# A change to a kernel

A Trainium2 kernel in raw Bass. Each change is traced through the code before it is run; then its result is given, and at the end why.

## The inputs

From the reference program:

~~~python
D_MODEL = 1024
BATCH = 1
SEQ = 256
DEPTH = 2
MLA_HEADS = 8
MLA_NOPE = 64
MLA_ROPE = 32
MLA_V = 64
MLA_Q_RANK = 384
MLA_KV_RANK = 256
DIFF_HEADS = 4
DIFF_HD = 64
DIFF_VD = 2 * DIFF_HD
CONV_CH = 512
CONV_K = 31
D_FF = 2816
FFN_CONV_K = 3
ROPE_THETA = 10000.0
Q_BLOCK = 128
NORM_EPS = 1e-6
N_BRANCH = 3
N_MOD = 6
DIFF_Q_COLS = DIFF_HEADS * 2 * DIFF_HD
DIFF_V_COLS = DIFF_HEADS * DIFF_VD
CONV_COLS = 2 * CONV_CH
GATE_COLS = N_BRANCH * D_MODEL
IN_SIZES = (MLA_Q_RANK, MLA_KV_RANK, MLA_ROPE, DIFF_Q_COLS, DIFF_Q_COLS, DIFF_V_COLS, CONV_COLS, GATE_COLS)
IN_COLS = sum(IN_SIZES)
kernel_name = 'hybrid_mla_diffattn_conformer_convffn_adaln'
~~~

The reference program's inputs, by name, type and shape:

~~~text
x: float32 [1, 256, 1024]
c: float32 [1, 1024]
positions: int32 [1, 256]
ada_w: float32 [2, 1024, 6144]
ada_b: float32 [2, 6144]
norm1_g: float32 [2, 1024]
w_in: float32 [2, 1024, 6304]
q_norm_g: float32 [2, 384]
w_uq: float32 [2, 384, 768]
kv_norm_g: float32 [2, 256]
w_ukv: float32 [2, 256, 1024]
w_out_mla: float32 [2, 512, 1024]
diff_lambda: float32 [2, 4, 64]
diff_subln_g: float32 [2, 128]
w_out_diff: float32 [2, 512, 1024]
conv_dw_w: float32 [2, 31, 512]
conv_dw_b: float32 [2, 512]
conv_ln_g: float32 [2, 512]
conv_ln_b: float32 [2, 512]
w_out_conv: float32 [2, 512, 1024]
w_o: float32 [2, 1024, 1024]
norm2_g: float32 [2, 1024]
w_up: float32 [2, 1024, 5632]
ffn_conv_w: float32 [2, 3, 5632]
ffn_conv_b: float32 [2, 5632]
w_down: float32 [2, 2816, 1024]
final_g: float32 [1024]
~~~

## The kernel

This version passes the check below. Parts that the changes do not touch are left out, as marked.

~~~python
import math
from contextlib import ExitStack
import concourse.bass as bass
import numpy as np
from concourse import mybir
F32 = mybir.dt.float32
F32R = mybir.dt.float32r
BF16 = mybir.dt.bfloat16
I32 = mybir.dt.int32
ALU = mybir.AluOpType
ACT = mybir.ActivationFunctionType
AX = mybir.AxisListType
P = 128
LAYERS, D, T = 2, 1024, 256
DT = D // P
HEADS_M, NOPE, ROPE, QR, KVR = 8, 64, 32, 384, 256
QT, KVT = QR // P, KVR // P
HEADS_D, HD = 4, 64
CONV_CH, TAPS = 512, 31
CT = CONV_CH // P
FF, FTAPS = 2816, 3
FT = FF // P
EPS = 1e-6
SCALE_M = 1.0 / math.sqrt(NOPE + ROPE)
SCALE_D = 1.0 / math.sqrt(HD)
# ... lines 26 to 40 left out
CHUNKS = DOWN + FT // 2
RAW = 4
# ... lines 43 to 48 stand in the diff
           "TM3A", "TM3B"]
OB_USES = ["V0", "PD0", "V1", "PD1", "PD2", "PD3", "PM0", "PM1", "PM2", "PM3"]
# ... lines 51 to 53 left out
SCORES_AT = {6: "D0", 8: "D1", 11: "D2", 13: "D3", 16: "M0", 21: "M1", 26: "M2", 31: "M3"}
# ... lines 55 to 62 left out
ADA_PART = 4
ADA_PARTS = [2, 3, 4, 5]
ADA_ONCE, ADA_GAP, ADA_CHUNKS = 8, 12, 16
ADA_STEPS = [1, 4, 7, 10, 14, 18, 23, 27, 31, 33, 35, 37] + [None] * 4
# ... lines 67 to 73 stand in the diff
SUM_LOADS = [59, 60, 61, 62, 70, 71, 71, 72, 73, 74, 74, 75]
SUM_BUF = [1, 2, 3, 0] * 3
SUM_REDUCE_AT = {69: 0, 72: 1, 74: 2}
def ada_loads(l, a):
# ... lines 78 to 80 left out
    return l * 9 + (a + 1 if a < ADA_GAP else 13 + late)
# ... lines 82 to 92 stand in the diff
ROWS_B = TAPS * CT
V_FW = V_CW + ROWS_B
V_LAM = V_FW + FTAPS * 2 * FT
NV = V_LAM + 2
C_ID, C_RD, C_INV, C_LAM = 0, 128, 256, 258
C_MASK = C_LAM + 2 * LAYERS
NC_CONST = C_MASK + 384
# ... lines 100 to 102 left out
def constants():
    c = np.zeros((P, NC_CONST), np.float32)
    c[:, C_ID:C_ID + P] = np.eye(P)
    for base in (0, HD):
# ... lines 107 to 116 left out
    for l in range(LAYERS):
        init = 0.8 - 0.6 * math.exp(-0.3 * l)
# ... lines 119 to 127 stand in the diff
    if MLA <= n < OUTS and (n - MLA) % 5 == 0:
# ... lines 129 to 151 left out
        self.eng, self.sem, self.n, self.base = eng, sem, 0, 0
    def link(self, ins, behind=0):
        ins.then_inc(self.sem, 1)
        self.n += 1
        self.eng.wait_ge(self.sem, self.base + self.n - behind)
def trunk_kernel(nc, x, c, positions, ada_w, ada_b, norm1_g, w_in, q_norm_g, w_uq, kv_norm_g, w_ukv, w_out_mla,
# ... lines 158 to 160 left out
    with stack:
        def sb(name, shape, dt=F32, where=stack):
            return where.enter_context(nc.sbuf_tensor(name, shape, dt))
        def bank(name):
            return stack.enter_context(nc.psum_tensor(name, [P, 512], F32))
        def sem(name):
            return stack.enter_context(nc.semaphore(name))
        xT = sb("xT", [P, DT, T])
        xn = sb("xn", [P, DT, T])
        buf = sb("buf", [P, DT, T])
        hH = sb("hH", [P, DT, T], F32R)
        hL = sb("hL", [P, DT, T], F32R)
# ... lines 173 to 178 left out
        ada_rows = sb("ada_rows", [P, 512])
        c_col = sb("c_col", [P, DT, 32])
        halves = sb("halves", [P, 2])
        cst = sb("cst", [P, C_MASK])
        maskb = sb("maskb", [P, 384], BF16)
        identb = sb("identb", [P, P], BF16)
        ones = sb("ones", [P, P])
        eps = sb("eps", [P, 1])
        half_pi = sb("half_pi", [P, 1])
        touch = sb("touch", [P, 1])
        vec_all = sb("vec_all", [P, LAYERS, NV])
        vec = sb("vec", [P, NV])
        fin_g = sb("fin_g", [P, DT])
        c_act = sb("c_act", [P, 3, DT])
        mod = sb("mod", [P, 6 * DT])
        gs = sb("gs", [P, 2, DT])
        lamb = sb("lamb", [P, 2, LAYERS])
        sub_g = sb("sub_g", [P, 1])
        lam_now = sb("lam_now", [P, 1])
        half_b = sb("half_b", [P, CT])
        cos = sb("cos", [P, 2, T])
        sin = sb("sin", [P, 2, T])
        turnM = cos[:, 1, :]
        rdev = sb("rdev", [P, 512])
        ident = cst[:, C_ID:C_ID + P]
# ... lines 204 to 206 left out
        first = ExitStack()
        rows = sb("rows", [P, 9, P], F32, first)
        lam_in = sb("lam_in", [P, LAYERS, 4, HD], F32, first)
        lam_p = sb("lam_p", [P, LAYERS, 2, HD], F32, first)
        lam_s = sb("lam_s", [P, LAYERS, 2], F32, first)
        mask = sb("mask", [P, 384], F32, first)
# ... lines 213 to 219 stand in the diff
        oBH = sb("oBH", [P, HEADS_D, T], F32R, mix)
# ... lines 221 to 262 left out
        sums = [ups[:, i:i + 2, :, :].rearrange("p a k t -> p (a k t)") for i in (0, 2)]
# ... lines 264 to 268 left out
        PB = [bank("PB0"), bank("PB1")]
        SC = [bank("SC0"), bank("SC1")]
        TR = bank("TR")
        OB = bank("OB")
        ST = bank("ST")
        MI = bank("MI")
        DN = [SC[0], SC[1], TR, OB]
        OUT = [PB, SC]
        s_cst, s_mask, s_x, s_pos, s_lam, s_vec = sem("cst_in"), sem("mask_in"), sem("x_in"), sem("pos_in"), sem("lam_in_s"), sem("vec_in")
# ... lines 278 to 280 left out
        pb_full, pb_read = sem("pb_full"), [sem("pb_read0"), sem("pb_read1")]
        tr_full, tr_read = sem("tr_full"), sem("tr_read")
        ob_full, ob_read = sem("ob_full"), sem("ob_read")
        st_full, st_read = sem("st_full"), sem("st_read")
        mi_full, mi_read = sem("mi_full"), sem("mi_read")
        sc_full, e_ready = sem("sc_full"), sem("e_ready")
# ... lines 287 to 293 stand in the diff
        x_ready, sq_ready, xn_ready, h_hi, h_lo = sem("x_ready"), sem("sq_ready"), sem("xn_ready"), sem("h_hi"), sem("h_lo")
        lat_y, lat_hi, lat_lo = sem("lat_y"), sem("lat_hi"), sem("lat_lo")
        roped, nb_ready, w_ready = sem("roped"), sem("nb_ready"), sem("w_ready")
        o_hi, sub_y, sub_hi, sub_lo = sem("o_hi"), sem("sub_y"), sem("sub_hi"), sem("sub_lo")
        conv_done, cen_ready, cen_sq, ln_y, ln_t, ln_u, ln_hi, ln_lo = (
            sem(n) for n in ("conv_done", "centred", "centred_sq", "ln_y", "ln_t", "ln_u", "ln_hi", "ln_lo"))
# ... lines 300 to 303 left out
        down_done, s_silu, s_cvec, s_abs, touched = (
            sem(n) for n in ("down_done", "silu_c", "c_in", "abs_made", "touched"))
# ... lines 306 to 308 left out
        vectors = [(V_ADAB, 0, by_rows(ada_b)), (V_N1, 0, by_rows(norm1_g)), (V_N2, 0, by_rows(norm2_g)),
# ... lines 310 to 312 left out
                   (0, 1, conv_dw_w.rearrange("l k (c p) -> (k c) l p", p=P)),
# ... lines 314 to 322 stand in the diff
            sp.sem_inc(down_used, RAW)
            for s in (*pb_read, ob_read, tr_read, st_read, e_ready, gy_ready, touched):
                sp.sem_inc(s, FREE)
# ... lines 326 to 333 left out
            def load(l, n, r=0):
                s = n % RAW
                if n < RAW:
                    sp.wait_ge(down_used, RAW + l * (FT // 2) + n - RAW + 1)
                elif n - RAW >= DOWN:
                    sp.wait_ge(down_used, RAW + l * (FT // 2) + n - RAW - DOWN + 1)
                else:
                    where, count = last_use(n - RAW)
                    if where == "pb":
                        sp.wait_ge(pb_full, l * PB_USES + count + 4 * r)
                    else:
                        sp.wait_ge(ob_full, l * len(OB_USES) + count)
                if n < LAT + 2:
                    src = in_v[l, :, :, n * 256:(n + 1) * 256]
                elif n == LAT + 2:
                    src = in_v[l, :, :, 512:512 + P + 2 * ROPE]
                elif n < MLA:
                    i, what = divmod(n - DIFF, 5)
                    col = (COL_DQ, COL_DK, COL_DV, COL_CONV_G, COL_CONV_A)[what] + 256 * i
                    src = in_v[l, :, :, col:col + 256]
                elif n < OUTS:
                    p, what = divmod(n - MLA, 5)
                    g = gate_of(n)
                    if what == 0:
                        src = uq_v[l, :, :, 256 * p:256 * (p + 1)]
                    elif what == 2:
                        src = ukv_v[l, :, :, 256 * p:256 * (p + 1)]
                    else:
                        src = in_v[l, :, :, COL_GATE + 256 * g:COL_GATE + 256 * (g + 1)]
                elif n < WO:
                    b, half = divmod(n - OUTS, 2)
                    src = outs_v[b][l, :, :, 512 * half:512 * (half + 1)]
                elif n < UP:
                    src = wo_v[l, :, :, 256 * (n - WO):256 * (n - WO + 1)]
                elif n < DOWN:
                    i, b = divmod(n - UP, 2)
                    src = up_v[l, :, :, bass.ds(r * 512 + (i * 256 + b * FF), 256)]
                else:
                    src = down_v[l, :, 2 * (n - DOWN):2 * (n - DOWN) + 2, :]
                k, w = src.shape[-2], src.shape[-1]
# ... lines 374 to 384 stand in the diff
                else:
                    src = ada_v[:, (LAYERS - 1) * DT + 2 * i:(LAYERS - 1) * DT + 2 * i + 2,
                                1024 * part:1024 * (part + 1)]
                b = ADA_BUF[a]
                sp.dma_start(ada[b][:, :, :], src).then_inc(ada_in[b], 16)
# ... lines 390 to 407 stand in the diff
                sp.dma_start(ada[at][:, :, :],
                             ada_v[:, (LAYERS - 1) * DT + 2 * i:(LAYERS - 1) * DT + 2 * i + 2,
                                   1024 * part:1024 * (part + 1)]).then_inc(ada_in[at], 16)
            def ada_behind(l, n):
# ... lines 412 to 422 left out
                if n < 2:
                    if l > 0:
                        for i in ((0,), (1, 2, 3))[n]:
# ... lines 426 to 432 stand in the diff
                        load(l, UP + j, r)
                for n in range(UP + 4 * UP_LOOPS, CHUNKS):
                    load(l, n)
                    ada_behind(l, n)
            for a in range(2):
                sp.wait_ge(out_ready[a], 2)
                sp.dma_start(out[0, a * P:(a + 1) * P, :],
                             xn[:, 4 * a:4 * a + 4, :].rearrange("p k t -> p (k t)")).then_inc(s_out, 16)
            sp.wait_ge(s_out, 32)
        @block.gpsimd
        def _(pool):
# ... lines 444 to 452 stand in the diff
            link(pool.tensor_scalar(ang[:, 0, :], turns[:, 0, :], cst[:, C_INV:C_INV + 1], None, ALU.mult))
            link(pool.tensor_scalar(turns[:, :, :], ang[:, :, :], 1.0 / (2 * math.pi), ROUND, ALU.mult, ALU.add))
# ... lines 455 to 464 stand in the diff
                ins = pool.tensor_tensor(buf[:, 0, :], buf[:, 0, :], buf[:, k, :], ALU.add)
# ... lines 466 to 469 left out
        def _(act):
# ... lines 471 to 484 stand in the diff
            def ada_evict_at(l, n):
# ... lines 486 to 488 left out
                if q == 1:
                    if l < LAYERS - 1:
# ... lines 491 to 498 stand in the diff
                        act.wait_ge(x_ready, l * DT + k + 1)
                    elif k % 2 == 0:
# ... lines 501 to 516 stand in the diff
                act.activation(wH[s][:, 0:size], raw[s][:, 0:size], ACT.Copy).then_inc(w_hi, 1)
            def full(l, u, r=0):
                act.wait_ge(pb_full, l * PB_USES + u + 1 + 4 * r)
                return PB[u % 2]
            def st_done(l, use):
                act.wait_ge(st_full, l * len(ST_USES) + ST_USES.index(use) + 1)
# ... lines 523 to 532 stand in the diff
            def exps(l, use):
# ... lines 534 to 539 left out
                ins.then_inc(e_ready, 1)
# ... lines 541 to 546 stand in the diff
                    m = 1 if n == 2 else 2
# ... lines 548 to 632 left out
            def up_step(l, n, r=0):
# ... lines 634 to 643 left out
                for t in range(2):
                    col = b * FT + 2 * i + t
                    ins = act.activation(dst[:, t, :], pb[:, t * T:(t + 1) * T], ACT.Identity,
                                         bias=vec[:, bass.ds(V_FB + col + 4 * r, 1)],
                                         scale=vec[:, bass.ds(V_FW + 2 * 2 * FT + col + 4 * r, 1)])
# ... lines 649 to 651 left out
                if b == 1:
# ... lines 653 to 665 stand in the diff
                        for u in range(2):
# ... lines 667 to 700 left out
        def _(dve):
# ... lines 702 to 716 left out
            dve.tensor_scalar_mul(c_col[:, :, 0], c_act[:, 2, :], 0.5).then_inc(s_silu, 1)
            for b in range(4):
                dve.wait_ge(s_xtr, b + 1)
                dve.tensor_copy(xT[:, 2 * b:2 * b + 2, :].rearrange("p k t -> p (k t)"), DN[b][:, :]).then_inc(x_ready, 2)
            def ada_end(part, order, source):
# ... lines 722 to 740 stand in the diff
                dve.tensor_tensor(wL[s][:, 0:size], raw[s][:, 0:size], wH[s][:, 0:size].bitcast(F32),
# ... lines 742 to 747 stand in the diff
                for k in range(DT + 2):
                    if k < DT:
                        dve.scalar_tensor_tensor(xn[:, k, :], xT[:, k, :], gs[:, which, k:k + 1], rdev[:, 0:T], ALU.mult,
                                                 ALU.mult).then_inc(xn_ready, 1)
                    if k >= 2:
                        j = k - 2
                        dve.wait_ge(h_hi, l * 2 * DT + which * DT + j + 1)
                        dve.scalar_tensor_tensor(hL[:, j, :], xn[:, j, :], mod[:, 3 * which * DT + j:3 * which * DT + j + 1],
                                                 hH[:, j, :].bitcast(F32), ALU.add, ALU.subtract).then_inc(h_lo, 1)
# ... lines 757 to 813 left out
            def taps(pair, k0, k1):
                for k in range(TAPS - 1 - k0, TAPS - 1 - k1, -1):
                    for t in (2 * pair, 2 * pair + 1):
# ... lines 817 to 821 left out
                        else:
                            link(ins, behind=1)
# ... lines 824 to 829 stand in the diff
                if n in (DIFF + 4, DIFF + 9):
                    i = (n - DIFF) // 5
                    u = PB_DIFF + 4 * i + 3
                    dve.wait_ge(pb_read[0], FREE + l * (PB_USES // 2) + (u - 1) // 2 + 1)
                    dve.wait_ge(pb_full, l * PB_USES + u + 1)
# ... lines 835 to 942 left out
            def ada_sums(l, n):
                steps = [b for b in range(len(SUM_STEPS)) if SUM_STEPS[b] == n]
                ends = [j for at, j in SUM_REDUCE_AT.items() if at + 1 == n]
                if not steps + ends:
# ... lines 947 to 953 stand in the diff
                    for b in steps:
                        part, i = divmod(b, ADA_PART)
                        acc = sums[part % 2]
                        dve.wait_ge(ada_in[SUM_BUF[b]], 16 * sum_loads(b))
                        for k in range(2):
# ... lines 959 to 965 stand in the diff
                                ins = dve.scalar_tensor_tensor(acc, w, c, acc, ALU.mult, ALU.add)
                            ins.then_inc(ada_sum, 1)
            def up_step(l, n, r=0):
# ... lines 969 to 991 left out
                if b == 1:
                    dve.wait_ge(g_hi, l * (FT // 2) + i + 1 + 2 * r)
                    dve.tensor_tensor(flat(gL[:, bass.ds(2 * i + 4 * r, 2), :]), flat(gy[:, :, :]),
# ... lines 995 to 1001 stand in the diff
                    dve.wait_ge(down_done, l * 3 + k // 2 + 1)
                dve.scalar_tensor_tensor(xT[:, k, :], DN[k // 2][:, (k % 2) * T:(k % 2 + 1) * T],
# ... lines 1004 to 1026 stand in the diff
                    low(l, n + 2)
                    ada_work(l, n)
                    u = PB_WO + n - WO
                    dve.wait_ge(pb_full, l * PB_USES + u + 1)
# ... lines 1031 to 1034 left out
                    ins.then_inc(pb_read[u % 2], 1)
                norm(l, 1)
# ... lines 1037 to 1048 stand in the diff
                for n in range(DOWN, CHUNKS):
                    ada_sums(l, n)
# ... lines 1051 to 1054 left out
                if l < LAYERS - 1:
                    for k in range(DT):
# ... lines 1057 to 1063 stand in the diff
                    for j in (k - 1, k):
                        dve.wait_ge(x_ready, LAYERS * DT + j + 1)
                        dve.tensor_scalar(fin[:, j, :], xT[:, j, :], fin_g[:, j:j + 1], None, ALU.mult).then_inc(fin_y, 1)
            dve.wait_ge(fin_root, 1)
            dve.reciprocal(rdev[:, 0:4], rdev[:, 0:4]).then_inc(fin_rms, 1)
# ... lines 1069 to 1074 left out
        def _(pe):
            def after(s, count):
                pe.wait_ge(s, count)
# ... lines 1078 to 1082 left out
            for b in range(4):
                for k in (2 * b, 2 * b + 1):
                    for a in range(2):
# ... lines 1086 to 1096 stand in the diff
                for k in range(2):
                    for half in range(2):
                        q = 2 * k + half
                        ins = pe.matmul(MI[32 * q:32 * q + 32, :], c_col[:, 2 * i + k, :],
                                        src[:, k, half * 512:(half + 1) * 512], start=(i == 0), stop=(i == ADA_PART - 1),
# ... lines 1102 to 1108 stand in the diff
                                    stop=True, skip_group_check=True)
                ins.then_inc(mi_full, 1)
            def reduce_ada(evicts):
                after(ada_out, evicts)
                for m in range(4):
                    ins = pe.matmul(MI[:, m:DT:4], ada_rows[:, m * P:(m + 1) * P], halves[:, :], start=True, stop=True,
                                    skip_group_check=True)
                ins.then_inc(mi_full, 1)
            def norm_sum(l, which):
                after(st_read, FREE + l * len(ST_USES) + ST_USES.index(("N1", "N2")[which]))
                for k in range(DT):
                    after(sq_ready, l * 2 * DT + which * DT + k + 1)
# ... lines 1121 to 1136 stand in the diff
            def pb_free(l, u, r=0):
                after(pb_read[u % 2], FREE + l * (PB_USES // 2) + u // 2 + 2 * r)
# ... lines 1139 to 1148 left out
            def cols(width, c0, m):
                return lambda w, k: w[:, k * width + c0:k * width + c0 + m]
# ... lines 1151 to 1167 left out
            def statistic(l, use):
# ... lines 1169 to 1187 left out
                for src, kt, at in sums:
# ... lines 1189 to 1194 stand in the diff
                return s.rearrange("p (b c) -> p b c", b=3)[:, 0::2, :]
            def attention(l, n):
# ... lines 1197 to 1232 left out
                              start=True, stop=True).then_inc(tr_full, 1)
# ... lines 1234 to 1239 stand in the diff
                        after(pb_read[u % 2], FREE + l * (PB_USES // 2) + u // 2 + 1)
# ... lines 1241 to 1253 left out
            def ada_step(l, a):
# ... lines 1255 to 1261 stand in the diff
                if q == 1:
# ... lines 1263 to 1275 left out
            def chunk(l, n, r=0):
# ... lines 1277 to 1346 left out
                else:
                    i = n - DOWN
                    after(g_lo, l * (FT // 2) + i + 1)
                    for k in range(DT):
                        ins = blocks(DN[k // 2][:, (k % 2) * T:(k % 2 + 1) * T], wh, wl, cols(1024, k * P, P), P, 2,
                                     lambda j: gH[:, 2 * i + j, :], lambda j: gL[:, 2 * i + j, :],
                                     first=(i == 0 and k % 2 == 0), last=(n == CHUNKS - 1))
# ... lines 1354 to 1362 stand in the diff
                    ada_at(l, n)
# ... lines 1364 to 1401 left out
def kernel(**inputs):
# ... lines 1403 to 1406 left out
    for name in _INS + ["consts"]:
# ... lines 1408 to 1413 stand in the diff
        if name == "w_uq":
# ... lines 1415 to 1423 left out
~~~

## The check

Each version is built for the chip and then run in the instruction-level simulator with its race detector on. The run must end, and the outputs must be finite and agree with the reference within bounds. A version can fail by a data race, a semaphore race, a deadlock, NaN or inf, wrong values, a read of memory that it has not written, or a refusal by the build. The simulator fills memory that was never written with NaN and refuses most reads of bytes that still belong to an earlier tile.

## Change 1, to the kernel above

~~~diff
--- before.py
+++ after.py
@@ -43,6 +43,7 @@
 SLOT = 2048
 UP_LOOPS = 4
 assert CHUNKS % RAW == 0 and LAYERS == 2
+GROUPS = 4
 PB_DIFF, PB_MLA, PB_OUTS, PB_WO, PB_UP = 4, 12, 32, 44, 48
 PB_USES = PB_UP + 22
 TR_USES = ["Rq0", "Rk0", "TD0", "Rq1", "TD1", "Rk1", "TD2", "TD3", "TM0A", "TM0B", "TM1A", "TM1B", "TM2A", "TM2B",
@@ -67,7 +68,6 @@
 ADA_LOADS = [n + 1 for n in ADA_STEPS[:ADA_GAP]] + [39, 40, 42, 41]
 ADA_BUF = [0] * ADA_GAP + [1, 2, 3, 0] * 2
 ADA_REDUCE_AT = {12: 0, 29: 1, 39: 2, UP + 4 * UP_LOOPS: 3}
-ADA_FIRST = 2 * ADA_PART
 assert len(ADA_STEPS) == ADA_CHUNKS and UP + 4 * UP_LOOPS == 59
 SUM_PARTS = [0, 1, 3]
 SUM_STEPS = [66, 67, 67, 68, 69, 70, 70, 71, 72, 73, 73, 73]
@@ -82,11 +82,11 @@
 def sum_loads(b):
     return (1 if SUM_BUF[b] else 13) + b // 4 + 1
 def ada_order(l, q):
-    return {0: l * 7 + 3, 1: 4, 2: l * 6 + 5, 3: l * 6 + 6}[q]
+    return {0: l * 7 + 1, 1: 2, 2: l * 6 + 3, 3: l * 6 + 4}[q]
 def ada_evicts(l, q):
-    return {0: l * 4 + 3, 1: 4, 2: l * 3 + 5, 3: l * 3 + 6}[q]
+    return {0: l * 4 + 1, 1: 2, 2: l * 3 + 3, 3: l * 3 + 4}[q]
 def ada_done(l, q):
-    return ADA_FIRST + {0: l * 16 + 4, 1: 8, 2: l * 12 + 12, 3: l * 12 + 16}[q]
+    return {0: l * 16 + 4, 1: 8, 2: l * 12 + 12, 3: l * 12 + 16}[q]
 V_N1, V_N2, V_ADAB, V_QG, V_KVG, V_CB, V_LNG, V_LNB, V_SUB, V_FB = 0, 8, 16, 64, 67, 69, 73, 77, 81, 82
 ROWS_A = V_FB + 2 * FT
 V_CW = ROWS_A
@@ -119,9 +119,9 @@
         c[:, C_LAM + 2 * l] = init
         c[:, C_LAM + 2 * l + 1] = 1.0 - init
     return c
-V_LINKS, V_LINKS_UP = 239, 14
+V_LINKS_UP = 14
 FREE = 1
-VEC_LOADS = 13
+VEC_LOADS, VEC_FIRST = 13, 3
 def chunk_size(n):
     if n == LAT + 2:
         return DT * (P + 2 * ROPE)
@@ -213,7 +213,7 @@
         ang = sb("ang", [P, 2, T], F32, first)
         turns = sb("turns", [P, 2, T], F32, first)
         pos_i = turns[:, 1, :].bitcast(I32)
-        ada_pre = sb("ada_pre", [P, ADA_FIRST, 2, 1024], F32, first)
+        ada_pre = sb("ada_pre", [P, 2 * GROUPS, 4, 512], F32, first)
         first.close()
         mix = ExitStack()
         G = sb("G", [P, 24, T], F32, mix)
@@ -287,7 +287,11 @@
         ada_in = [sem(f"ada_in{i}") for i in range(4)]
         ada_used, ada_out = sem("ada_used"), sem("ada_rows_out")
         ada_sum = sem("ada_summed")
-        ada_pre_in = [sem(f"ada_pre_in{i}") for i in range(ADA_FIRST)]
+        ada_pre_in = [sem(f"ada_pre_in{i}") for i in range(2 * GROUPS)]
+        pre_used, pre_out, pre_full, pre_read = (
+            sem(n) for n in ("group_products", "group_rows_out", "group_collected", "group_added"))
+        s_vec_rest, s_vtr_rest, s_vt_rest = sem("vec_rest_in"), sem("vec_rest_turned"), sem("vecs_rest_made")
+        scale_ready, rms_ready = sem("scale_ready"), sem("rms_inverted")
         v_link, p_link = sem("v_link"), sem("p_link")
         s_const, s_ones, s_xtr, s_vtr, s_vt = sem("const_made"), sem("ones_made"), sem("x_turned"), sem("vec_turned"), sem("vecs_made")
         s_cth, s_ang, s_table, s_lame, s_lamx = sem("c_tanh"), sem("angles"), sem("tables"), sem("lam_sums"), sem("lam_exp")
@@ -314,9 +318,9 @@
                    (0, 2, ffn_conv_w[:, 0:2, :].rearrange("l k (c p) -> (k c) l p", p=P)),
                    (0, 3, ffn_conv_w[:, 2, :].rearrange("l (c p) -> c l p", p=P))]
         assert len(vectors) == VEC_LOADS
-        def load_vectors(eng, some):
+        def load_vectors(eng, some, done):
             for at, q, v in some:
-                eng.dma_start(rows[at:at + v.shape[0], q:8:4, :], v).then_inc(s_vec, 16)
+                eng.dma_start(rows[at:at + v.shape[0], q:8:4, :], v).then_inc(done, 16)
         block = stack.enter_context(nc.Block())
         @block.sync
         def _(sp):
@@ -374,11 +378,9 @@
                 sp.dma_start(raw[s][:, 0:k * w].rearrange("p (k c) -> p k c", k=k), src).then_inc(raw_in[s], 16)
             def load_ada(l, a):
                 part, i = ADA_PARTS[a // ADA_PART % len(ADA_PARTS)], a % ADA_PART
-                if a == 0:
-                    sp.wait_ge(mi_full, 2)
-                if a < ADA_CHUNKS:
-                    sp.wait_ge(ada_used, ADA_FIRST + l * 12 + (a if a < ADA_GAP else a - 3))
-                else:
+                if 0 < a < ADA_CHUNKS:
+                    sp.wait_ge(ada_used, l * 12 + (a if a < ADA_GAP else a - 3))
+                elif a:
                     sp.wait_ge(ada_sum, 2 * (a - ADA_CHUNKS + 9))
                 if a < ADA_CHUNKS:
                     src = ada_v[:, bass.ds(l * DT + 2 * i, 2), 1024 * part:1024 * (part + 1)]
@@ -390,18 +392,21 @@
             sp.dma_start(xn[:, :, :].rearrange("p (a k) t -> p a (k t)", a=2),
                          x[0, :, :].rearrange("(a p) d -> p a d", p=P)).then_inc(s_x, 16)
             sp.dma_start(pos_i[:, :], positions.broadcast_to([P, T])).then_inc(s_pos, 16)
-            sp.dma_start(mask[:, :], consts[:, C_MASK:NC_CONST]).then_inc(s_mask, 16)
+            for g in range(GROUPS):
+                for h in range(2):
+                    sp.dma_start(ada_pre[:, 2 * g + h, :, :],
+                                 ada_v[:, 4 * h:4 * h + 4, 512 * g:512 * (g + 1)]).then_inc(ada_pre_in[2 * g + h], 16)
+                if g < 2:
+                    load(0, g)
+            load(0, 2)
+            load_vectors(sp, vectors[VEC_FIRST:], s_vec_rest)
             sp.dma_start(lam_in[:, :, :, :].rearrange("p l a b -> p (l a b)"),
                          diff_lambda.rearrange("(o l) a b -> o (l a b)", o=1).broadcast_to([P, LAYERS * 4 * HD])).then_inc(s_lam, 16)
-            for a in range(ADA_FIRST):
-                load_vectors(sp, vectors[1 + 4 * a:5 + 4 * a] if a in (1, 2) else [])
-                part, i = divmod(a, ADA_PART)
-                sp.dma_start(ada_pre[:, a, :, :],
-                             ada_v[:, 2 * i:2 * i + 2, 1024 * part:1024 * (part + 1)]).then_inc(ada_pre_in[a], 16)
+            sp.dma_start(mask[:, :], consts[:, C_MASK:NC_CONST]).then_inc(s_mask, 16)
             def load_sum(b):
                 part, i = SUM_PARTS[b // ADA_PART], b % ADA_PART
                 if b < ADA_PART:
-                    sp.wait_ge(ada_used, ADA_FIRST + ADA_GAP + b + 1)
+                    sp.wait_ge(ada_used, ADA_GAP + b + 1)
                 else:
                     sp.wait_ge(ada_sum, 2 * (b - 3))
                 at = SUM_BUF[b]
@@ -426,7 +431,8 @@
                             load_ada(LAYERS - 2, ADA_CHUNKS + i)
             for l in range(LAYERS):
                 for n in range(UP):
-                    load(l, n)
+                    if l or n > 2:
+                        load(l, n)
                     ada_behind(l, n)
                 with sp.Fori(0, UP_LOOPS) as r:
                     for j in range(4):
@@ -444,9 +450,7 @@
             chain = Chain(pool, p_link)
             link = chain.link
             pool.wait_ge(s_cst, 16)
-            pool.wait_ge(s_mask, 16)
-            pool.tensor_copy(maskb[:, :], mask[:, :])
-            pool.tensor_copy(identb[:, :], ident).then_inc(s_const, 1)
+            pool.tensor_copy(identb[:, :], ident)
             pool.wait_ge(s_pos, 16)
             link(pool.tensor_copy(turns[:, 0, :], pos_i[:, :]))
             pool.tensor_scalar(ang[:, 1, :], turns[:, 0, :], cst[:, C_INV + 1:C_INV + 2], None, ALU.mult)
@@ -455,10 +459,12 @@
             link(pool.tensor_scalar(turns[:, :, :], turns[:, :, :], ROUND, None, ALU.subtract))
             flat2 = lambda t: t[:, :, :].rearrange("p k t -> p (k t)")
             for part in (TWO_PI_1, TWO_PI_2, TWO_PI_3):
-                link(pool.tensor_scalar(rdev[:, :], flat2(turns), -part, None, ALU.mult))
-                link(pool.tensor_tensor(flat2(ang), flat2(ang), rdev[:, :], ALU.add))
+                link(pool.tensor_scalar(flat2(sin), flat2(turns), -part, None, ALU.mult))
+                link(pool.tensor_tensor(flat2(ang), flat2(ang), flat2(sin), ALU.add))
             edge = float(np.nextafter(np.float32(math.pi), np.float32(0)))
             pool.tensor_scalar(ang[:, :, :], ang[:, :, :], edge, -edge, ALU.min, ALU.max).then_inc(s_ang, 1)
+            pool.wait_ge(s_mask, 16)
+            pool.tensor_copy(maskb[:, :], mask[:, :]).then_inc(s_const, 1)
             pool.wait_ge(sq_ready, LAYERS * 2 * DT + 1)
             for k in range(1, DT - 2):
                 pool.wait_ge(sq_ready, LAYERS * 2 * DT + k + 1)
@@ -471,14 +477,17 @@
             act.dma_start(rows[0:DT, 8, :], c[0, :].rearrange("(k p) -> k p", p=P)).then_inc(s_cvec, 16)
             act.dma_start(cst[:, :], consts[:, 0:C_MASK]).then_inc(s_cst, 16)
             act.dma_start(rows[DT:2 * DT, 8, :], final_g.rearrange("(k p) -> k p", p=P)).then_inc(s_cvec, 16)
-            load_vectors(act, vectors[0:5])
+            load_vectors(act, vectors[0:VEC_FIRST], s_vec)
             act.wait_ge(s_vt, 1)
             act.activation(c_act[:, 1, :], c_act[:, 0, :], ACT.Tanh, scale=0.5).then_inc(s_cth, 1)
-            for l in range(LAYERS):
-                act.wait_ge(s_vtr, 2 + l)
-                for at, count, b in ((0, ROWS_A, 0), (V_CW, ROWS_B, P), (V_FW, 4 * FT, 2 * P), (V_FW + 4 * FT, 2 * FT, 3 * P)):
-                    ins = act.activation(vec_all[:, l, at:at + count], PB[l][:, b:b + count], ACT.Copy)
-                ins.then_inc(s_vt, 1)
+            def evict_first(l):
+                act.activation(vec_all[:, l, 0:V_QG], SC[0][:, l * V_QG:(l + 1) * V_QG], ACT.Copy).then_inc(s_vt, 1)
+            def evict_rest(l):
+                act.wait_ge(s_vtr_rest, l + 1)
+                for at, count, b in ((V_QG, ROWS_A - V_QG, 0), (V_CW, ROWS_B, P), (V_FW, 4 * FT, 2 * P),
+                                     (V_FW + 4 * FT, 2 * FT, 3 * P)):
+                    ins = act.activation(vec_all[:, l, at:at + count], SC[l][:, b:b + count], ACT.Copy)
+                ins.then_inc(s_vt_rest, 1)
             def ada_evict(count):
                 act.wait_ge(ada_used, count)
                 act.activation(ada_rows[:, :], MI[:, :], ACT.Copy).then_inc(ada_out, 1)
@@ -491,8 +500,6 @@
                         ada_evict(ada_done(l, q))
                 else:
                     ada_evict(ada_done(l, q))
-            act.wait_ge(s_lame, 1)
-            act.activation(lam_s[:, :, :], lam_s[:, :, :], ACT.Exp).then_inc(s_lamx, 1)
             def squares(l, which):
                 for k in range(DT):
                     if which == 0:
@@ -501,16 +508,16 @@
                         u = PB_WO + k // 2
                         act.wait_ge(pb_read[u % 2], FREE + l * (PB_USES // 2) + u // 2 + 1)
                     act.activation(buf[:, k, :], xT[:, k, :], ACT.Square).then_inc(sq_ready, 1)
-            squares(0, 0)
-            act.wait_ge(s_ang, 1)
-            act.wait_ge(s_ones, 1)
-            act.activation(turns[:, :, :], ang[:, :, :], ACT.Abs).then_inc(s_abs, 1)
-            act.activation(sin[:, 0, :], ang[:, 0, :], ACT.Sin)
-            act.activation(turnM[96:128, :], ang[96:128, 1, :], ACT.Sin)
-            act.wait_ge(s_abs, 1)
-            act.activation(cos[:, 0, :], turns[:, 0, :], ACT.Sin, bias=half_pi[:, :], scale=-1.0)
-            act.activation(turnM[0:96, :], turns[0:96, 1, :], ACT.Sin, bias=half_pi[0:96, :],
-                           scale=-1.0).then_inc(s_table, 1)
+            def tables():
+                act.wait_ge(s_ang, 1)
+                act.wait_ge(s_ones, 1)
+                act.activation(turns[:, :, :], ang[:, :, :], ACT.Abs).then_inc(s_abs, 1)
+                act.activation(sin[:, 0, :], ang[:, 0, :], ACT.Sin)
+                act.activation(turnM[96:128, :], ang[96:128, 1, :], ACT.Sin)
+                act.wait_ge(s_abs, 1)
+                act.activation(cos[:, 0, :], turns[:, 0, :], ACT.Sin, bias=half_pi[:, :], scale=-1.0)
+                act.activation(turnM[0:96, :], turns[0:96, 1, :], ACT.Sin, bias=half_pi[0:96, :],
+                               scale=-1.0).then_inc(s_table, 1)
             def high(l, n, r=0):
                 s, size = n % RAW, chunk_size(n)
                 act.wait_ge(raw_in[s], (l * (CHUNKS // RAW) + n // RAW + 1 + r) * 16)
@@ -523,10 +530,13 @@
             def root(l, which):
                 act.wait_ge(st_full, l * len(ST_USES) + ST_USES.index(("N1", "N2")[which]) + 1)
                 act.activation(rdev[:, 0:T], ST[:, 0:T], ACT.Sqrt, bias=eps[:, :], scale=1.0 / D).then_inc(st_read, 1)
+                if l + which:
+                    tanh_again(l, which)
+            def tanh_again(l, which):
                 act.wait_ge(touched, FREE + 2 * l + which)
                 act.activation(touch[:, :], eps[:, :], ACT.Tanh).then_inc(touched, 1)
-            def shifted(l, which):
-                for k in range(DT):
+            def shifted(l, which, some=range(DT)):
+                for k in some:
                     act.wait_ge(xn_ready, l * 2 * DT + which * DT + k + 1)
                     shift = mod[:, 3 * which * DT + k:3 * which * DT + k + 1]
                     act.activation(hH[:, k, :], xn[:, k, :], ACT.Identity, bias=shift).then_inc(h_hi, 1)
@@ -541,6 +551,12 @@
             def mixer_step(l, n):
                 ada_evict_at(l, n)
                 high(l, n + 2)
+                if l == 0 and n == 2:
+                    for m in range(LAYERS):
+                        evict_rest(m)
+                if l == 0 and n == 4:
+                    act.wait_ge(s_lame, 1)
+                    act.activation(lam_s[:, :, :], lam_s[:, :, :], ACT.Exp).then_inc(s_lamx, 1)
                 if n - 1 in SCORES_AT:
                     exps(l, SCORES_AT[n - 1])
                 if n < LAT + 3:
@@ -653,13 +669,29 @@
                     act.wait_ge(gy_ready, FREE + l * (FT // 2) + i + 1 + 2 * r)
                     act.activation(gH[:, bass.ds(2 * i + 4 * r, 2), :].rearrange("p k t -> p (k t)"),
                                    gy[:, :, :].rearrange("p k t -> p (k t)"), ACT.Copy).then_inc(g_hi, 1)
-            ada_evict(ADA_PART)
+            def group_evict(g):
+                act.wait_ge(pre_used, g + 1)
+                act.activation(ada_rows[:, :], MI[:, :], ACT.Copy).then_inc(pre_out, 1)
+            squares(0, 0)
+            act.wait_ge(s_vtr, 1 + LAYERS)
+            for l in range(LAYERS):
+                evict_first(l)
+            group_evict(0)
             root(0, 0)
-            ada_evict(2 * ADA_PART)
             high(0, 0)
+            shifted(0, 0, range(0, 2))
+            group_evict(1)
+            tables()
+            tanh_again(0, 0)
+            shifted(0, 0, range(2, 4))
             high(0, 1)
+            group_evict(2)
+            shifted(0, 0, range(4, 6))
+            group_evict(3)
+            shifted(0, 0, range(6, 8))
             for l in range(LAYERS):
-                shifted(l, 0)
+                if l:
+                    shifted(l, 0)
                 for n in range(WO):
                     mixer_step(l, n)
                     if n >= WO - 2:
@@ -722,19 +754,20 @@
                 dve.wait_ge(mi_full, order)
                 dve.tensor_tensor(mod[:, part * DT:(part + 1) * DT], MI[:, 0:DT],
                                   source[:, V_ADAB + part * DT:V_ADAB + (part + 1) * DT], ALU.add).then_inc(mi_read, 1)
-            dve.wait_ge(s_lam, 16)
+            dve.wait_ge(s_cst, 16)
             for l in range(LAYERS):
-                ins = dve.tensor_tensor(lam_p[:, l, :, :], lam_in[:, l, 0::2, :], lam_in[:, l, 1::2, :], ALU.mult)
-            link(ins)
-            dve.tensor_reduce(lam_s[:, :, :], lam_p[:, :, :, :], AX.X, ALU.add).then_inc(s_lame, 1)
-            for l in range(LAYERS):
-                ins = dve.tensor_copy(vec_all[:, l, V_LAM:V_LAM + 2], cst[:, C_LAM + 2 * l:C_LAM + 2 * l + 2])
-            link(ins)
-            dve.wait_ge(s_lamx, 1)
-            link(dve.tensor_tensor(lamb[:, 0, :], lam_s[:, :, 1], lam_s[:, :, 0], ALU.subtract))
-            link(dve.tensor_tensor(lamb[:, 1, :], lamb[:, 0, :], vec_all[:, :, V_LAM], ALU.subtract))
-            dve.wait_ge(s_vt, 1 + LAYERS)
-            ada_end(0, 1, vec_all[:, 0, :])
+                dve.tensor_copy(vec_all[:, l, V_LAM:V_LAM + 2], cst[:, C_LAM + 2 * l:C_LAM + 2 * l + 2])
+            def lam_sums():
+                dve.wait_ge(s_lam, 16)
+                for m in range(LAYERS):
+                    ins = dve.tensor_tensor(lam_p[:, m, :, :], lam_in[:, m, 0::2, :], lam_in[:, m, 1::2, :], ALU.mult)
+                link(ins)
+                dve.tensor_reduce(lam_s[:, :, :], lam_p[:, :, :, :], AX.X, ALU.add).then_inc(s_lame, 1)
+            def lam_end():
+                dve.wait_ge(s_lamx, 1)
+                link(dve.tensor_tensor(lamb[:, 0, :], lam_s[:, :, 1], lam_s[:, :, 0], ALU.subtract))
+                link(dve.tensor_tensor(lamb[:, 1, :], lamb[:, 0, :], vec_all[:, :, V_LAM], ALU.subtract))
+                link(dve.tensor_copy(lam_now[:, :], lamb[:, 1, 0:1]))
             def low(l, n, r=0):
                 s, size = n % RAW, chunk_size(n)
                 dve.wait_ge(w_hi, l * CHUNKS + n + 1 + 4 * r)
@@ -742,6 +775,24 @@
                                   ALU.subtract).then_inc(w_lo[s], 1)
             def flat(t):
                 return t.rearrange("p k t -> p (k t)")
+            def group_norm(g):
+                parts = lambda t: t.rearrange("p (a k) -> p a k", a=2)
+                dve.wait_ge(pre_full, g + 1)
+                dve.tensor_tensor(parts(mod[:, 0:2 * DT])[:, :, 2 * g:2 * g + 2], parts(OB[:, 8 * g:8 * g + 8:2]),
+                                  parts(vec_all[:, 0, V_ADAB:V_ADAB + 2 * DT])[:, :, 2 * g:2 * g + 2],
+                                  ALU.add).then_inc(pre_read, 1)
+                dve.wait_ge(pre_read, g + 1)
+                dve.scalar_tensor_tensor(gs[:, 0, 2 * g:2 * g + 2], mod[:, DT + 2 * g:DT + 2 * g + 2], 1.0,
+                                         vec_all[:, 0, V_N1 + 2 * g:V_N1 + 2 * g + 2], ALU.add, ALU.mult).then_inc(scale_ready, 1)
+                dve.wait_ge(scale_ready, g + 1)
+                for k in (2 * g, 2 * g + 1):
+                    dve.scalar_tensor_tensor(xn[:, k, :], xT[:, k, :], gs[:, 0, k:k + 1], rdev[:, 0:T], ALU.mult,
+                                             ALU.mult).then_inc(xn_ready, 1)
+            def group_low(g):
+                for k in (2 * g, 2 * g + 1):
+                    dve.wait_ge(h_hi, k + 1)
+                    dve.scalar_tensor_tensor(hL[:, k, :], xn[:, k, :], mod[:, k:k + 1], hH[:, k, :].bitcast(F32), ALU.add,
+                                             ALU.subtract).then_inc(h_lo, 1)
             def norm(l, which):
                 dve.wait_ge(st_read, FREE + l * len(ST_USES) + (1, 7)[which])
                 link(dve.reciprocal(rdev[:, 0:T], rdev[:, 0:T]))
@@ -824,6 +875,11 @@
             def mixer_step(l, n):
                 if n < OUTS:
                     low(l, n + 2)
+                if l == 0 and n == 2:
+                    lam_sums()
+                    flush_vectors(l)
+                if l == 0 and n == 5:
+                    lam_end()
                 ada_work(l, n)
                 if n - 1 in SCORES_AT:
                     weights(l, SCORES_AT[n - 1])
@@ -947,7 +1003,7 @@
                     return
                 if l < LAYERS - 1:
                     for j in ends:
-                        dve.wait_ge(mi_full, 7 + j)
+                        dve.wait_ge(mi_full, 5 + j)
                         dve.tensor_tensor(mod[:, SUM_PARTS[j] * DT:(SUM_PARTS[j] + 1) * DT], MI[:, 0:2 * DT:2],
                                           vec_all[:, LAYERS - 1, V_ADAB + SUM_PARTS[j] * DT:V_ADAB + (SUM_PARTS[j] + 1) * DT],
                                           ALU.add).then_inc(mi_read, 1)
@@ -959,7 +1015,7 @@
                             w, c = ada[SUM_BUF[b]][:, k, :], c_col[:, 2 * i + k, 0:1]
                             if i + k == 0:
                                 if part == 2:
-                                    dve.wait_ge(mi_full, 7)
+                                    dve.wait_ge(mi_full, 5)
                                 ins = dve.tensor_scalar(acc, w, c, None, ALU.mult)
                             else:
                                 dve.wait_ge(ada_sum, 2 * b + k)
@@ -995,7 +1051,7 @@
                                       flat(gH[:, bass.ds(2 * i + 4 * r, 2), :]).bitcast(F32), ALU.subtract).then_inc(g_lo, 1)
             def add_down(l, k):
                 if k == 0:
-                    dve.wait_ge(mi_read, l * 6 + 6)
+                    dve.wait_ge(mi_read, l * 6 + 4)
                 if k == DT - 2:
                     dve.wait_ge(down_used, RAW + (l + 1) * (FT // 2))
                 elif k % 2 == 0:
@@ -1004,23 +1060,36 @@
                                          mod[:, 5 * DT + k:5 * DT + k + 1], xT[:, k, :], ALU.mult,
                                          ALU.add).then_inc(x_ready, 1)
             def flush_vectors(l):
+                if l == 0:
+                    dve.wait_ge(s_vt_rest, LAYERS)
                 link(dve.tensor_copy(vec[:, :], vec_all[:, l, :]))
                 dve.tensor_scalar_mul(vec[:, V_CW:V_CW + ROWS_B], vec[:, V_CW:V_CW + ROWS_B], 0.5)
                 dve.tensor_scalar_mul(half_b[:, :], vec[:, V_LNB:V_LNB + CT], 0.5)
-                dve.tensor_scalar(sub_g[:, :], vec[:, V_SUB:V_SUB + 1], vec[:, V_LAM + 1:V_LAM + 2], None, ALU.mult)
-                dve.tensor_copy(lam_now[:, :], lamb[:, 1, bass.ds(l, 1)])
-                dve.wait_ge(mi_read, l * 6 + 2)
+                link(dve.tensor_scalar(sub_g[:, :], vec[:, V_SUB:V_SUB + 1], vec[:, V_LAM + 1:V_LAM + 2], None, ALU.mult))
+                if l == 0:
+                    return
+                dve.tensor_copy(lam_now[:, :], lamb[:, 1, l:l + 1])
+                dve.wait_ge(mi_read, l * 7)
                 link(dve.scalar_tensor_tensor(gs[:, 0, :], mod[:, DT:2 * DT], 1.0, vec[:, V_N1:V_N1 + DT], ALU.add, ALU.mult))
+            dve.wait_ge(st_read, FREE + 1)
+            dve.reciprocal(rdev[:, 0:T], rdev[:, 0:T]).then_inc(rms_ready, 1)
+            dve.wait_ge(s_vt, 1 + LAYERS)
+            dve.wait_ge(rms_ready, 1)
+            group_norm(0)
+            low(0, 0)
+            group_low(0)
+            group_norm(1)
+            group_low(1)
+            low(0, 1)
+            group_norm(2)
+            group_low(2)
+            group_norm(3)
+            group_low(3)
             dve.wait_ge(s_table, 1)
-            low(0, 0)
-            ada_end(1, 2, vec_all[:, 0, :])
-            before_loop = chain.n
             for l in range(LAYERS):
-                chain.base, chain.n = l * V_LINKS + before_loop, 0
-                flush_vectors(l)
-                norm(l, 0)
-                if l < 1:
-                    low(l, 1)
+                if l:
+                    flush_vectors(l)
+                    norm(l, 0)
                 for n in range(WO):
                     mixer_step(l, n)
                 for n in range(WO, UP):
@@ -1037,12 +1106,11 @@
                 ahead = chain.n
                 chain.n = 0
                 with dve.Fori(0, UP_LOOPS) as r:
-                    chain.base = l * V_LINKS + before_loop + ahead + r * V_LINKS_UP
+                    chain.base = ahead + r * V_LINKS_UP
                     for j in range(4):
                         up_step(l, UP + j, r)
                 assert chain.n == V_LINKS_UP, chain.n
-                chain.n = ahead + UP_LOOPS * V_LINKS_UP
-                chain.base = l * V_LINKS + before_loop
+                chain.n, chain.base = ahead + UP_LOOPS * V_LINKS_UP, 0
                 for n in range(UP + 4 * UP_LOOPS, DOWN):
                     ada_work(l, n)
                     up_step(l, n)
@@ -1057,7 +1125,6 @@
                         add_down(l, k)
                 if l < LAYERS - 1:
                     low(l + 1, 1)
-                assert chain.n == V_LINKS, chain.n
             for k in range(DT):
                 add_down(LAYERS - 1, k)
                 if k % 2:
@@ -1086,11 +1153,15 @@
                         ins = pe.transpose(DN[b][:, (k % 2) * T + a * P:(k % 2) * T + (a + 1) * P],
                                            x_rows[:, a, k * P:(k + 1) * P], ident)
                 ins.then_inc(s_xtr, 1)
-            after(s_vec, 16 * VEC_LOADS)
+            after(s_vec, 16 * VEC_FIRST)
+            after(x_ready, 2)
             for l in range(LAYERS):
-                for q, count in enumerate((ROWS_A, ROWS_B, 4 * FT, 2 * FT)):
-                    ins = pe.transpose(PB[l][:, q * P:q * P + count], rows[0:count, 4 * l + q, :], ident[0:count, 0:count])
-                ins.then_inc(s_vtr, 1)
+                pe.transpose(SC[0][:, l * V_QG:(l + 1) * V_QG], rows[0:V_QG, 4 * l, :],
+                             ident[0:V_QG, 0:V_QG]).then_inc(s_vtr, 1)
+            def turn_rest(l):
+                for q, (lo, hi) in enumerate(((V_QG, ROWS_A), (0, ROWS_B), (0, 4 * FT), (0, 2 * FT))):
+                    ins = pe.transpose(SC[l][:, q * P:q * P + hi - lo], rows[lo:hi, 4 * l + q, :], ident[lo:hi, lo:hi])
+                ins.then_inc(s_vtr_rest, 1)
             after(s_ones, 1)
             after(s_vt, 1)
             def ada_products(src, i):
@@ -1102,7 +1173,7 @@
                                         tile_position=(0, 32 * q), skip_group_check=True)
                 ins.then_inc(ada_used, 1)
             def reduce_sums(j):
-                after(mi_read, 6 + j)
+                after(mi_read, 4 + j)
                 after(ada_sum, 2 * ADA_PART * (j + 1))
                 for m in range(DT):
                     ins = pe.matmul(MI[:, 2 * m:2 * m + 2], sums[j % 2][:, m * P:(m + 1) * P], ones[:, 0:2], start=True,
@@ -1121,16 +1192,6 @@
                     ins = pe.matmul(ST[:, 0:T], ones[:, :], buf[:, k, :], start=(k == 0), stop=(k == DT - 1))
                 ins.then_inc(st_full, 1)
             after(s_silu, 1)
-            for part in range(2):
-                if part:
-                    after(mi_read, part)
-                for i in range(ADA_PART):
-                    after(ada_pre_in[ADA_PART * part + i], 16)
-                    ada_products(ada_pre[:, ADA_PART * part + i, :, :], i)
-                if part == 0:
-                    norm_sum(0, 0)
-                reduce_ada(part + 1)
-            after(s_const, 1)
             def split_ready(l, n, r=0):
                 after(w_lo[n % RAW], l * (CHUNKS // RAW) + n // RAW + 1 + r)
                 return wH[n % RAW], wL[n % RAW]
@@ -1189,6 +1250,31 @@
                     for k in range(kt):
                         ins = pe.matmul(ST[:, at:at + T], ones[:, :], src[:, k, :], start=(k == 0), stop=(k == kt - 1))
                 ins.then_inc(st_full, 1)
+            def group_products(g, h):
+                after(ada_pre_in[2 * g + h], 16)
+                for q in range(4):
+                    ins = pe.matmul(MI[32 * q:32 * q + 32, :], c_col[:, 4 * h + q, :], ada_pre[:, 2 * g + h, q, :],
+                                    start=(h == 0), stop=(h == 1), tile_position=(0, 32 * q), skip_group_check=True)
+                if h == 1:
+                    ins.then_inc(pre_used, 1)
+            def collect(g):
+                after(pre_out, g + 1)
+                for m in range(4):
+                    at = 8 * g + 2 * m
+                    ins = pe.matmul(OB[:, at:at + 2], ada_rows[:, m * P:(m + 1) * P], ones[:, 0:2], start=True, stop=True,
+                                    skip_group_check=True)
+                ins.then_inc(pre_full, 1)
+            def first_chunk(n, g):
+                wh, wl = split_ready(0, n)
+                for k in (2 * g, 2 * g + 1):
+                    after(h_lo, k + 1)
+                    for t in range(2):
+                        out, at = PB[n][:, t * T:(t + 1) * T], cols(256, t * P, P)
+                        pe.matmul(out, at(wh, k), hh(k), start=k == 0 and t == 0, stop=False, skip_group_check=True)
+                        pe.matmul(out, at(wh, k), hl(k), start=False, stop=False, skip_group_check=True)
+                        ins = pe.matmul(out, at(wl, k), hh(k), start=False, stop=k == DT - 1, skip_group_check=True)
+                if g == GROUPS - 1:
+                    ins.then_inc(pb_full, 1)
             def h_part(l, which):
                 return lambda k: (h_lo, l * 2 * DT + which * DT + k + 1)
             def diagonal(s):
@@ -1234,6 +1320,8 @@
                 if n in SCORES_AT:
                     use = SCORES_AT[n]
                     h = int(use[1])
+                    if (l, n) == (0, min(SCORES_AT)):
+                        after(s_const, 1)
                     after(roped, l * 8 + (2 * (h // 2 + 1) if use[0] == "D" else 4 + h + 1))
                     if use[0] == "M":
                         u = PB_MLA + 5 * h + 2
@@ -1255,7 +1343,8 @@
                 b = ADA_BUF[a]
                 after(ada_in[b], ada_loads(l, a) * 16)
                 if a % ADA_PART == 0:
-                    after(mi_read, l * 6 + 2 + a // ADA_PART if a < ADA_CHUNKS else 9)
+                    if l or a:
+                        after(mi_read, l * 6 + a // ADA_PART if a < ADA_CHUNKS else 7)
                 ada_products(ada[b], a % ADA_PART)
             def ada_at(l, n):
                 q = ADA_REDUCE_AT.get(n)
@@ -1354,9 +1443,35 @@
                         if n == CHUNKS - 1 and k in (1, 3, 5):
                             ins.then_inc(down_done, 1)
                     ins.then_inc(down_used, 1)
+            group_products(0, 0)
+            group_products(0, 1)
+            norm_sum(0, 0)
+            after(x_ready, DT)
+            collect(0)
+            group_products(1, 0)
+            first_chunk(0, 0)
+            group_products(1, 1)
+            collect(1)
+            group_products(2, 0)
+            first_chunk(0, 1)
+            group_products(2, 1)
+            first_chunk(1, 0)
+            collect(2)
+            group_products(3, 0)
+            first_chunk(1, 1)
+            first_chunk(0, 2)
+            group_products(3, 1)
+            first_chunk(1, 2)
+            collect(3)
+            first_chunk(0, 3)
+            first_chunk(1, 3)
             for l in range(LAYERS):
                 for n in range(UP):
-                    chunk(l, n)
+                    if l or n > 1:
+                        chunk(l, n)
+                    if (l, n) == (0, 2):
+                        for m in range(LAYERS):
+                            turn_rest(m)
                     attention(l, n)
                     if n in STATS_AT:
                         statistic(l, STATS_AT[n])
@@ -1408,6 +1523,9 @@
         a = constants() if name == "consts" else np.ascontiguousarray(inputs[name])
         if name == "w_ukv":
             a = np.ascontiguousarray(a.reshape(LAYERS, KVR, HEADS_M // 2, 2, 2, NOPE).swapaxes(3, 4)).reshape(a.shape)
+        if name == "ada_w":
+            front = a[0, :, 0:2 * D].reshape(D, 2, GROUPS, D // GROUPS).swapaxes(1, 2).reshape(D, 2 * D)
+            a = np.concatenate([np.concatenate([front, a[0, :, 2 * D:]], axis=1)[None], a[1:]], axis=0)
         if name == "w_in":
             swapped = np.r_[COL_K_ROPE + ROPE // 2:COL_K_ROPE + ROPE, COL_K_ROPE:COL_K_ROPE + ROPE // 2]
             a = np.concatenate([a[:, :, :COL_K_ROPE + ROPE], a[:, :, swapped], a[:, :, COL_K_ROPE + ROPE:]], axis=2)
~~~

### Trace

1. Hunks in order.
- Constants: GROUPS=4 added; ADA_FIRST and V_LINKS removed; VEC_FIRST=3 added; ada_order, ada_evicts and ada_done renumbered.
- SBUF: `ada_pre` reshaped to [P, 8, 4, 512].
- Semaphores: pre_used, pre_out, pre_full, pre_read, s_vec_rest, s_vtr_rest, s_vt_rest, scale_ready and rms_ready are new.
- load_vectors: takes the semaphore to raise.
- SP: group loads, early load(0,0..2), then the remaining vectors, lambda and mask; load_ada and load_sum waits change.
- Pool: mask copy moves last; scratch is `sin` in place of `rdev`.
- ACT: evict_first, evict_rest, tables, tanh_again and group_evict; Exp moves to step 4.
- DVE: lam_sums, lam_end, group_norm, group_low, flush_vectors at step 2, cumulative chain counts.
- PE: first vector transposes into SC[0], turn_rest into SC[l], group_products, collect (OB), first_chunk (PB), s_const moved.
- Host: layer 0's first 2048 `ada_w` columns are permuted.

2. Host layout. `reshape(D, 2, GROUPS, 256).swapaxes(1, 2)` orders columns (g, part, 256). Group g is columns 512g to 512g+511, and m=0..3 means part m//2, tile 2g+m%2. `OB[:, 8 * g:8 * g + 8:2]` picks the four m results, and `parts(mod)[:, :, 2g:2g+2]` takes them in that order. Columns agree. `ada_pre` stays at 8·4·512·4 = 65536 bytes, as 8·2·1024·4 was, so space does not grow.

3. Group products. Quadrant q accumulates k=q (h=0, start) and k=4+q (h=1, stop). Each quadrant gets one start per group over the full bank, as the Trainium skill's PSUM page asks for accumulation groups. `collect` sums all partitions with `ones`, so four partial rows add up.

4. MI, ada_rows and OB reuse. collect(0) waits pre_out 1 before group_products(1,0) rewrites MI. group_evict(1) waits pre_used 2, raised behind collect(0) on PE, so `ada_rows` is free. Does collect(1) overwrite OB while DVE reads it? It needs pre_out 2; ACT reaches that evict after shifted(0..1), which needs xn_ready 2, which follows the DVE read. Groups 2 and 3 repeat the pattern with xn_ready 4 and 6.

5. Deadlock in the prologue. ACT evict(1) needs pre_used 2. PE gets there after first_chunk(0,0), which needs w_lo from low(0,0) (w_hi 1 from high(0,0)) and h_lo 2 (h_hi 2 from shifted 0..1). All stand earlier on their queues. Middle trip: first_chunk(0,1) needs h_lo 4, made by shifted(2,4) before evict(2); first_chunk(1,0) needs low(0,1), after high(0,1). Last: evict(3) needs pre_used 4, behind first_chunk(0,2) with h_lo 6, already made. No cycle.

6. first_chunk flags: start only at k=0,t=0; it clears the bank's bits, so t=1 overwrites first and then adds. pb_full rises to 1 for chunk 0, then 2 for chunk 1, matching `full`.

7. Counts. mi_full in layer 0: parts 1,2,3,4, sums 5,6,7; DVE waits `5 + j`. Layer 1: 8, 9, 10, equal to l*7+1, l*6+3 and l*6+4. ada_used ends layer 0 at 20, and a=8 in layer 1 waits 20, which is ada_done(1,0). `add_down` waits 4 and 10. flush in layer 1 waits mi_read 7, reached by the last sum. These agree. The removed wait of load_ada at a=0: ada[0] is loaded there for the first time; its allocation line is left out, so nothing is claimed from it.

8. Chain. `ahead = chain.n` with base 0, base `ahead + r * 14` in the loop, then n=ahead+56 and base 0. For r=0 and r=3 the targets are ahead+1.. and ahead+43..ahead+56, and the next link is ahead+57. Consistent.

9. rdev and sin. Pool scratch is now `sin`, finished through its links before s_ang; ACT writes sin[:,0,:] after waiting s_ang. `eps` in the earlier root: PE waited s_ones before pre_used, on which ACT waits. The DVE reciprocal waits st_read FREE+1 and guards its result with rms_ready.

10. SC banks. The first vector transposes wait `after(x_ready, 2)`, which frees SC[0]=DN[0]. SC[1] is freed by `after(x_ready, DT)`. evict_first reads SC[0] before it issues h_hi; PE has h_lo 8 before turn_rest writes there. Scores at n=6 need w_lo of chunk 6, from high(0,6) at ACT step 4, behind evict_rest at step 2. The banks are ordered.

11. Vector rows, first part. ACT issues vectors[0:3] on s_vec, and PE waits `after(s_vec, 16 * VEC_FIRST)` = 48, three loads. They cover rows 0..63 of q=0 in both layers, exactly what `rows[0:V_QG, 4 * l, :]` reads.

12. Vector rows, rest. SP issues `load_vectors(sp, vectors[VEC_FIRST:], s_vec_rest)`: ten DMAs, writing rows 64..125 of q=0 and all of q=1,2,3, to raise s_vec_rest to 160. Who waits on it? `turn_rest(l)` goes straight into `pe.transpose(SC[l][:, q * P:...], rows[lo:hi, 4 * l + q, :], ...)`. Its call is `if (l, n) == (0, 2): for m in range(LAYERS): turn_rest(m)`, with no wait in front. The removed `after(s_vec, 16 * VEC_LOADS)` used to cover all 13 loads. No printed line waits on s_vec_rest, and the name is new, so no untouched left-out line can hold such a wait.

13. Does another wait close it? PE at n=2 has waited for w_lo of chunk 2, hence raw_in[2] of load(0,2), issued before these ten DMAs. For a DMA issued later on SP, the Trainium skill's DMA page says that completion is not FIFO per issuing engine: a later k = 1 DMA's semaphore says nothing about an earlier k = 16 DMA's other engines; but load(0,3), issued behind the ten, has 128 partitions and so k = 16, and that case does not settle it. The DMA writes to `rows` and the PE reads of `rows` have no wait on s_vec_rest between them.

14. Remaining: lam_in is guarded by s_lam 16, mask by s_mask 16, maskb by s_const before the first scores. The V_LAM copies precede several DVE self-waits. No earlier fault appears.

15. Weighing: the missing wait of step 12 is missing on every schedule, first at turn_rest(0) reading rows 64..125 of layer 0. If the DMAs happened to be late the read would meet unwritten bytes, but chunk 2 comes well after their issue, so the detector's report of a race is the expected first failure. Forecast: a data race on `rows`.

Verdict before the run: it fails with a data race (chance of passing: 4 in 100).

### Result

The version failed with a data race.

~~~text
PsumBankConflict: PSUM bank conflict (core 0): PE WRITE(SC0) and the earlier PE WRITE(SC0) both use PSUM bank 2, partitions 0-31, and nothing orders them: the earlier instruction is PE instruction #224 and engine PE is only synchronized with PE instructions through #171. PSUM collision: two Tensor Engine matmuls from different row tiles (stationary operands at SBUF partitions 64 and 0, tiling mode 64x128) write the same PSUM bank quadrant (partitions 0-127 and 0-127) without ordering. The PE array runs different row tiles of one tiling mode concurrently; on trn2 this is NRT error 1004 (PSUM_COLLISION) at 4 or more fp32 columns per matmul and silently wrong sums at 1-2 columns.
Prior Instruction I-4337 :  PE Matmult out=[dt.float32@SC0_set:[[512, 128], [1, 62]]] in=[dt.float32@cst_set+16832:[[262, 62], [1, 62]], dt.float32@rows_set+73728:[[1152, 62], [1, 128]]] start_tensor_calc=True stop_tensor_calc=True is_transpose=True tile_size=(64, 128) tile_position=(64, 0) 
Current Instruction I-4340 :  PE Matmult out=[dt.float32@SC0_set+384:[[512, 128], [1, 44]]] in=[dt.float32@cst_set:[[262, 44], [1, 44]], dt.float32@rows_set+384:[[1152, 44], [1, 128]]] start_tensor_calc=True stop_tensor_calc=True is_transpose=True tile_size=(64, 128) tile_position=(0, 0)  update:S[vec_rest_turned]++1
~~~

## Trying a fix

The message names two transposes of turn_rest(0). I-4337 is q=0: rows[64:126], 62 rows from partition 64, so row tile (64, 0). I-4340 is q=3: rows[0:44], 44 rows, row tile (0, 0) of the same 64x128 mode. Both write SC0, columns 0..61 and 384..427, and the PE has synchronized only through #171 while the earlier one is #224. The changed range `(V_QG, ROWS_A)` set this off: the old transpose started at row 0 and spanned 126. A repair must keep these transposes off the row tile at 64. Reading rows 0 to 125 again does so with no semaphore between transposes; the eviction then starts at column V_QG. Step 12's separate missing wait on s_vec_rest is mended too.

~~~diff
--- before.py
+++ after.py
@@ -485,5 +485,5 @@
             def evict_rest(l):
                 act.wait_ge(s_vtr_rest, l + 1)
-                for at, count, b in ((V_QG, ROWS_A - V_QG, 0), (V_CW, ROWS_B, P), (V_FW, 4 * FT, 2 * P),
+                for at, count, b in ((V_QG, ROWS_A - V_QG, V_QG), (V_CW, ROWS_B, P), (V_FW, 4 * FT, 2 * P),
                                      (V_FW + 4 * FT, 2 * FT, 3 * P)):
                     ins = act.activation(vec_all[:, l, at:at + count], SC[l][:, b:b + count], ACT.Copy)
@@ -1160,6 +1160,7 @@
                              ident[0:V_QG, 0:V_QG]).then_inc(s_vtr, 1)
             def turn_rest(l):
-                for q, (lo, hi) in enumerate(((V_QG, ROWS_A), (0, ROWS_B), (0, 4 * FT), (0, 2 * FT))):
-                    ins = pe.transpose(SC[l][:, q * P:q * P + hi - lo], rows[lo:hi, 4 * l + q, :], ident[lo:hi, lo:hi])
+                after(s_vec_rest, 16 * (VEC_LOADS - VEC_FIRST))
+                for q, count in enumerate((ROWS_A, ROWS_B, 4 * FT, 2 * FT)):
+                    ins = pe.transpose(SC[l][:, q * P:q * P + count], rows[0:count, 4 * l + q, :], ident[0:count, 0:count])
                 ins.then_inc(s_vtr_rest, 1)
             after(s_ones, 1)
~~~

Every transpose of turn_rest now starts at partition 0, so no tile at 64 meets I-4340's. Rows 64 to 125 land in columns 64 to 125, where the eviction now reads them; evict_first has finished with SC0. The wait asks for 160, ten loads issued on SP before any load that needs later compute, so it adds no cycle. The risk left is a hidden fault in reused memory of `first`, whose allocation is partly left out, or in later counts. Chance of passing: 77 in 100.

The patched version passed the check.

The run confirms that with both hunks the check passes; the patched version was not run on a chip. The row-tile conflict is cured and the change kept; what is given up is that q=0 transposes rows 0 to 63 a second time. The try's "must keep these transposes off the row tile at 64" is too strong: a semaphore wait between the differing tiles would order them as well. The added s_vec_rest wait was not tested alone.

## Why change 1 failed

The rule that decides is in the message and on the Trainium skill's PSUM page: TensorE writes from different row tiles of one tiling mode may not reach one bank and quadrant at the same time, and it is up to software to order them. Before the change every vector transpose started at row 0, so all sat on row tile 0.

The page measured error 1004 for colliding row tiles. Here two transposes of 124 and 88 rows stand between the pair, and no run showed whether the pair would still overlap, so harm from this pair on a chip is unclear.

The trace in hindsight. The forecast of a failing data race was right, but it rests on the wrong cause: steps 12 and 13 decided on the missing `s_vec_rest` wait.
Step 10, "The banks are ordered": false, the q=0 and q=3 transposes write `SC0` from different row tiles, unordered.
Step 14, "No earlier fault appears": false, the row-tile conflict was reported first.
Step 15, "a data race on `rows`": the report is a PSUM conflict on `SC0`.
The missing wait stands nevertheless by the code: ten loads raise 160 and no printed line of the failing version awaits them. The patched version waits for 160; whether the checker would have reported the missing wait is not known, since no run had the row tiles cured and that wait absent. Step 3's sum over partitions rests on the left-out fill of `c_col`.

To carry over. When a change gives a transpose or matmul of at most 64 rows a new start partition, row count or PSUM bank, list the tiling mode and row tile of every PE write to the same bank and quadrant. Where two of one mode use different row tiles, find the semaphore wait or the explicit drain that orders them. When loads are moved to a new semaphore, search for a wait on that name.
